# A change to a kernel

A Trainium2 kernel in raw Bass. Each change is traced through the code before it is run; then its result is given, and at the end why.

## The inputs

From the reference program:

~~~python
D_MODEL = 1024
BATCH = 1
SEQ = 512
DEPTH = 1
CHUNK = 64
SGU_BLOCK = 128
D_A = 1024
A_GROUPS = 8
A_GROUP_DIM = D_A // A_GROUPS
D_B = 1024
POOL_WINDOWS = (2, 4, 8, 16)
B_GROUPS = len(POOL_WINDOWS)
B_GROUP_DIM = D_B // B_GROUPS
D_C = 1024
CONV_WIDTH = 3
N_BRANCH = 3
SPLIT_SIZES = (D_A, D_A, D_A, D_B, D_B, D_C, D_C, D_C, D_C, N_BRANCH * D_MODEL)
N_IN = sum(SPLIT_SIZES)
SPLIT_OFFSETS = tuple(int(o) for o in np.cumsum(SPLIT_SIZES)[:-1])
RMS_EPS = 1e-6
LN_EPS = 1e-5
DEPTH_2 = 2
N_EVEN = (DEPTH_2 + 1) // 2
N_ODD = DEPTH_2 // 2
EPS = 1e-6
W_A = 1024
S5_GROUP = 16
S5_GROUPS = W_A // S5_GROUP
S5_STATE = 64
S5_DT_MIN = 1e-3
S5_DT_MAX = 1e-1
W_B = 1024
CONV_K = 31
EV_INNER = W_A + W_B
EV_IN = 2 * W_A + 3 * W_B
GLA_HEADS = 4
GLA_DV = 2048
GLA_DK = GLA_DV // 2
GLA_HK = GLA_DK // GLA_HEADS
GLA_HV = GLA_DV // GLA_HEADS
GLA_LOWRANK = 16
GLA_TAU = 16.0
GLA_CHUNK = 64
OD_IN = 2 * GLA_DK + 2 * GLA_DV + GLA_LOWRANK
_drawn_inputs = setup_inputs
def setup_inputs(seed=0):
    out = dict(first_inputs(seed))
    for name, value in second_inputs(seed + 1).items():
        if name != "x":
            out[name + "_2"] = value
    return out
def setup_inputs(seed=0):
    import zlib
    import numpy as np
    out = dict(_drawn_inputs(seed))
    spreads = {}
    factors = {'sgu_ln_g': 4.017,
     'sgu_ln_b': 8.0,
     'sgu_b': 3.22,
     'pool_b': 8.0,
     'conv_b': 8.0,
     's5_lambda_re_2': 200.0,
     's5_b_glu_2': 8.0,
     'conv_ln_b_2': 3.204,
     's5_lambda_im_2': 28.376,
     's5_log_dt_2': 30.528,
     's5_b_re_2': 38.88,
     's5_b_im_2': 39.656,
     's5_c_re_2': 39.024,
     's5_c_im_2': 38.84}
    for name, (base, spread) in spreads.items():
        noise = np.random.default_rng([zlib.crc32(name.encode()), seed]).standard_normal(out[name].shape)
        drawn = base * np.exp(spread * noise) if base else spread * noise
        out[name] = __import__('jax').numpy.asarray(drawn.astype(out[name].dtype))
    for name, factor in factors.items():
        out[name] = (out[name] * factor).astype(out[name].dtype)
    return out
~~~

## The kernel

This version passes the check below. Parts that the changes do not touch are left out, as marked.

~~~python
from contextlib import ExitStack
import numpy as np
import concourse.bass as bass
from concourse import mybir
F32 = mybir.dt.float32
F32R = mybir.dt.float32r
U32 = mybir.dt.uint32
ALU = mybir.AluOpType
ACT = mybir.ActivationFunctionType
P = 128
SEQ = 512
D = 1024
KT = D // P
# ... lines 14 to 27 left out
T4 = 4
NCH = SEQ // T4
# ... lines 30 to 33 left out
PAIRS = D // (2 * S5_GROUP)
# ... lines 35 to 52 left out
def _add(name, chunks=0, side=0, a=0, d=0, lo=None):
    JOBS.append((name, chunks, side, a, d, lo))
# ... lines 55 to 64 left out
for _i in range(4):
# ... lines 66 to 68 left out
for _i in range(2):
    _add(f"k.{_i}", side=1, a=4)
for _i in range(2):
    _add(f"sgu.{_i}", side=1, d=4)
# ... lines 73 to 75 left out
for _i in range(2):
    _add(f"pool.{_i}", side=1, d=4)
# ... lines 78 to 86 left out
_add("u_t.0", side=4, lo=("h", 20))
_add("u_t.1", side=4, lo=("h", 24))
_add("b_val.0", 4, 0, 4)
_add("b_gate.0", 4, 0, 4)
_section("a_in", a=4)
for _u in range(2):
    _add(f"s5_t.{_u}", side=1, a=4)
for _i in range(4):
    _add(f"s5_z.{_i}", side=1, a=4)
_add("b_val.1", 4, 0, 4)
_add("b_gate.1", 4, 0, 4)
# ... lines 98 to 106 stand in the diff
_add("var", a=1)
_add("ev_a.1", 4, 0, 4)
_section("pw", d=4)
_section("ev_b", d=4)
_add("u2_t.0", side=4, lo=("h", 44))
_add("u2_t.1", side=4, lo=("h", 48))
_add("lr", a=1)
NAMES = [j[0] for j in JOBS]
# ... lines 115 to 120 left out
def side_after(name, k=0):
    i = NAMES.index(name)
    return _sum(2, i) + (k if k else JOBS[i][2])
def act_after(name, k=0):
    i = NAMES.index(name)
    return _sum(3, i) + (k if k else JOBS[i][3])
# ... lines 127 to 140 left out
    before = 16 * (N_STATIC // RING) + 32
# ... lines 142 to 148 left out
    def inc(self, instruction):
        instruction.then_inc(self.sem, 1)
        self.n += 1
        return self.n
    def wait(self, n=None):
        self.eng.wait_ge(self.sem, self.base + (self.n if n is None else n))
def three_branch_s5_gla_kernel(nc, a, out):
    ctx = ExitStack()
    with ctx:
# ... lines 158 to 171 left out
        def put(name, where, shape, dt=F32, skip=0):
            return nc.alloc_sbuf_tensor_at(name, [P, *shape], dt, offset=at[where] + skip, align_bytes=4)
# ... lines 174 to 176 left out
        HH = put("HH", "HH", [KT, SEQ], F32R)
        HL = put("HL", "HL", [KT, SEQ], F32R)
        YH = put("YH", "YH", [KT, SEQ], F32R)
        YL = put("YL", "YL", [KT, SEQ], F32R)
# ... lines 181 to 185 left out
        CH = put("CH", "R1", [KT, PPAD + SEQ])
        U = put("U", "R2", [KT, SEQ])
        X = put("X", "R3", [TT, D])
        WIN = put("WIN", "R3", [3, PPAD + SEQ])
# ... lines 190 to 196 left out
        PW = put("PW", "R6", [4, 2, 256])
        FROW = put("FROW", "R6", [D])
        PR = put("PR", "R6", [3, P])
        GRE = put("GRE", "YH", [PAIRS, 5, S5_GROUP])
        GNI = put("GNI", "YH", [PAIRS, 5, S5_GROUP], skip=10240)
        TM = put("TM", "YH", [PAIRS, 64], skip=20480)
        CRAW = put("CRAW", "YH", [2, 4, P], skip=28672)
        KS = put("KS", "YH", [PAIRS // 2, T4, S5_GROUP], skip=28672)
        WST = put("WST", "R4", [2, PAIRS, T4, S5_GROUP])
        BRAW = put("BRAW", "R5", [2, PAIRS, S5_GROUP], skip=12288)
        WTS = put("WTS", "R3", [2, PAIRS, 64])
        PT = put("PT", "R3", [2, PAIRS, S5_GROUP])
        DT2 = put("DT2", "R3", [PAIRS, 64], skip=4096)
        LS = put("LS", "R6", [20, PAIRS], skip=1536)
# ... lines 211 to 216 left out
        ST2 = put("ST2", "PRM", [2, PAIRS])
        STAT = put("STAT", "SMALL", [4, 4], skip=272)
        BNA = put("BNA", "SMALL", [4, 2], skip=336)
        EPS = put("EPS", "SMALL", [2], skip=368)
        BNS = put("BNS", "R6", [TT, 2, 6])
        CP = put("CP", "R1", [KT, CPAD + SEQ])
        UT = put("UT", "R2", [PAIRS, NCH])
# ... lines 224 to 230 stand in the diff
        BZ = put("BZ", "R5", [KT, SEQ])
        XN2 = put("XN2", "R5", [TT, D])
        MU = put("MU", "R6", [SEQ])
        RS = put("RS", "R6", [SEQ])
        ONES = put("ONES", "R6", [P], skip=2048)
        GLUV = put("GLUV", "R6", [2, NC], skip=4096)
        GATEV = put("GATEV", "R4", [2, NC])
        SQ = put("SQ", "R3", [KT, SEQ])
        TAB = put("TAB", "R6", [2, PAIRS, SEG_CH])
        LAM64 = put("LAM64", "R6", [3, PAIRS], skip=4096)
        Q0 = put("Q0", "R6", [2, PAIRS, SEG_CH // 2], skip=4608)
        SEG1 = put("SEG1", "R5", [2, PAIRS, SEG])
        SEG2 = put("SEG2", "R5", [2, PAIRS, SEG], skip=2048)
        SEGV = put("SEGV", "R5", [2, 2, PAIRS - PP, SEG], skip=4096)
# ... lines 245 to 251 stand in the diff
        BC = put("BC", "R1", [2, SEQ], skip=8192)
        ET = put("ET", "R1", [2, SEQ], skip=12288)
        LWR = put("LWR", "R4", [KT, LOWRANK], skip=8192)
        LWH = put("LWH", "R4", [KT, P], F32R)
        LWL = put("LWL", "R4", [KT, P], F32R, skip=4096)
        QD = put("QD", "R4", [2, SEQ])
        KE = put("KE", "R4", [2, SEQ], skip=4096)
        KD1 = put("KD1", "R4", [2, TT, CHUNK], skip=8192)
        KTK = put("KTK", "R4", [TT, 2, P], skip=12288)
        PROW1 = put("PROW1", "R4", [D])
        V2 = put("V2", "R5", [TT, HV])
        RR = put("RR", "R5", [4, SEQ], skip=8192)
        ATS = put("ATS", "R6", [TT, P])
        CMASK = put("CMASK", "R6", [P], skip=2048)
        SMASK = put("SMASK", "R6", [2 * SEQ], skip=2560)
        GU = put("GU", "R6", [HK], skip=6656)
# ... lines 268 to 270 left out
        OH = put("OH", "YH", [4, SEQ], F32R)
        OL = put("OL", "YH", [4, SEQ], F32R, skip=8192)
        ST = put("ST", "YL", [2, 2, HV])
        ON = put("ON", "YL", [TT, HV], skip=8192)
        KX = put("KX", "YL", [2, SEQ], skip=8192)
        QX = put("QX", "YL", [2, SEQ], skip=12288)
        PS = ctx.enter_context(nc.psum_tensor("PS", [P, 8, NC], F32))
        def bank(name, m):
            return PS[:, 4 * (NAMES.index(name) % 2) + m, :]
        d_wt = nc.dram_tensor("d_wt", [P, 2, PAIRS, P], F32, kind="Internal").ap()
        d_g = nc.dram_tensor("d_g", [P, 2, PAIRS, P], F32, kind="Internal").ap()
        d_tm = nc.dram_tensor("d_tm", [P, PAIRS, P], F32, kind="Internal").ap()
        d_x1 = nc.dram_tensor("d_x1", [SEQ, D], F32, kind="Internal").ap()
        w_loaded = [sem(f"w_loaded{i}") for i in range(RING)]
        w_hi, w_lo, weights_used = sem("w_hi"), sem("w_lo"), sem("weights_used")
        banks_act, banks_dve, side_done = sem("banks_act"), sem("banks_dve"), sem("side_done")
        act_seq, dve_seq, pool_seq = sem("act_seq"), sem("dve_seq"), sem("pool_seq")
        h_hi, h_lo, y_hi, y_lo = sem("h_hi"), sem("h_lo"), sem("y_hi"), sem("y_lo")
        x_in, prm_in, lam_in, c_in, b_in, sg_in, ln_in, d_in, bs_in = (sem(n) for n in (
            "x_in_unused", "prm_in", "lam_in", "c_in", "b_in", "sg_in", "ln_in", "d_in", "bs_in"))
        pw_in, x_again, frow_in, wt_in, vt_in, t6_in, x1_out, x1_in, prow0_in = (sem(n) for n in (
# ... lines 292 to 309 left out
        states, conv_done = sem("states"), sem("conv_done")
        dve_states = sem("dve_states")
        carried, fixed_pool, fixed_dve = sem("carried"), sem("fixed_pool"), sem("fixed_dve")
# ... lines 313 to 330 left out
        def col(name, kt, n=1):
# ... lines 332 to 346 left out
        def _(sp):
# ... lines 348 to 353 left out
            for name, n in rows:
                src = a[name][0] if name == "conv_w" else a[name]
                sp.dma_start(PR[r0:r0 + 8 * n, 0, :], src.rearrange("k (r p) -> (k r) p", p=P)).then_inc(prm_in, 16)
# ... lines 357 to 361 left out
            def halves_out(dst, src, which):
                for g in range(2):
                    half = slice(64 * g, 64 * g + 64)
                    sp.dma_start(dst[half, :, half], src(half)).then_inc(which, 16)
            def chunk(n, src, first=False):
# ... lines 367 to 369 left out
                sp.dma_start(WR[:, slot, :, :], src.rearrange("(k p) n -> p k n", p=P)).then_inc(w_loaded[slot], 16)
            def c_tables():
                for i, name in enumerate(("s5_c_re_2", "s5_c_im_2")):
                    src = a[name][0].rearrange("(t r g) p n -> r g p t n", r=8, g=2)
                    for r in range(8):
                        for g in range(2):
                            sp.dma_start(CRAW[16 * r:16 * r + 16, i, :, 64 * g:64 * g + 64], src[r, g]).then_inc(c_in, 16)
# ... lines 377 to 410 left out
            sp.wait_ge(banks_act, act_after("w_t.3"))
# ... lines 412 to 417 left out
            sp.wait_ge(side_done, side_after("sgu.1"))
# ... lines 419 to 427 left out
            sp.wait_ge(side_done, side_after("pool.1"))
            sp.dma_start(FROW[:, :], a["final_g"].rearrange("(o n) -> o n", o=1).broadcast_to([P, D])).then_inc(frow_in, 16)
# ... lines 430 to 440 left out
            sp.wait_ge(zeros_out, 16 * 10)
            sp.wait_ge(m_acc, 16)
            for ri in range(2):
                sp.dma_start(WT[ri][:, :, :].rearrange("p r n -> p (r n)"), d_wt[:, ri].rearrange("p r n -> p (r n)")).then_inc(wt_in, 16)
            section("a_in", ev_in, EV_IN["a_in"])
            unit("b_val.1", ev_in, EV_IN["b_val"] + NC)
            unit("b_gate.1", ev_in, EV_IN["b_gate"] + NC)
            sp.wait_ge(side_done, side_after("s5_z.3"))
            def vt_in_half(i):
                sp.dma_start(VT[i][:, :, :, :].rearrange("p r g n -> p r (g n)"),
                             d_g[:, :, 16 * i:16 * i + 16, :].rearrange("p r g n -> p r (g n)")).then_inc(vt_in, 16)
            def t6_in_half(i):
                sp.dma_start(T6[i][:, :, :].rearrange("p g n -> p (g n)"),
                             d_tm[:, 16 * i:16 * i + 16, :].rearrange("p g n -> p (g n)")).then_inc(t6_in, 16)
            vt_in_half(0)
            t6_in_half(0)
# ... lines 457 to 467 stand in the diff
            sp.wait_ge(sq_used, KT)
            sp.dma_start(X1[:, :, :], tokens(d_x1)).then_inc(x1_in, 16)
            sp.wait_ge(ya_final, 8)
            sp.dma_start(LWR[:, :, :], a["od_w_in_2"][0][:, 6 * D:6 * D + LOWRANK].rearrange("(k p) n -> p k n", p=P)).then_inc(lw_in, 16)
            section("pw", a["conv_w_pw_2"][0], 0)
            section("ev_b", ev_out[D:2 * D, :], 0)
            sp.wait_ge(weights_used, used_after("pw.1"))
            sp.dma_start(PROW0[:, :], a["norm_post_2"][0:1, :].broadcast_to([P, D])).then_inc(prow0_in, 16)
            od_in, od_out = a["od_w_in_2"][0], a["od_w_out_2"][0]
            def head_chunk(n, j, pieces):
                sp.wait_ge(w_lo, n + (j - RING + 1))
                for c0, width, src in pieces:
                    sp.dma_start(WR[:, j % RING, :, c0:c0 + width],
                                 src.rearrange("(k p) n -> p k n", p=P)).then_inc(w_loaded[j % RING], 16)
# ... lines 482 to 509 left out
            sp.dma_start(PROW1[:, :], a["norm_post_2"][1:2, :].broadcast_to([P, D])).then_inc(prow1_in, 16)
# ... lines 511 to 515 left out
        def _(pool):
# ... lines 517 to 613 left out
            pool.wait_ge(banks_act, act_after("c_t"))
# ... lines 615 to 631 left out
            pool.wait_ge(side_done, side_after("w_t.3"))
            for ri in range(2):
                pool.tensor_copy(WST[:, ri, :, 0:T4 - 1, :],
                                 WST[:, ri, :, T4 - 1:T4, :].to_broadcast([P, PAIRS, T4 - 1, S5_GROUP])).then_inc(pool_rep, 1)
            pool.wait_ge(side_done, side_after("sgu.1"))
# ... lines 637 to 662 left out
            pool.wait_ge(banks_act, act_after("s5_z.3"))
# ... lines 664 to 697 left out
            for n, (b, ri) in enumerate(FIX_POOL):
                for q in range(2):
# ... lines 700 to 703 left out
                    if q and n in (FIX_HALF - 1, len(FIX_POOL) - 1):
                        o.then_inc(fixed_pool, 1)
                        pool.wait_ge(fixed_pool, 1 + (n > FIX_HALF))
# ... lines 707 to 725 left out
        def _(act):
# ... lines 727 to 734 left out
            def split(count=4):
                for n in range(state["chunk"], min(state["chunk"] + count, N_STATIC)):
# ... lines 737 to 739 left out
                    act.activation(WH[:, n % RING, :, :], WR[:, n % RING, :, :], ACT.Copy).then_inc(w_hi, 1)
                state["chunk"] = min(state["chunk"] + count, N_STATIC)
            def rms_tile(x, t, junk, sq, std):
                act.activation(junk, x, ACT.Square, accum_out=STAT[:, 0, t:t + 1]).then_inc(sq, 1)
                act.wait_ge(sq, t + 1)
                act.activation(STAT[:, 1, t:t + 1], STAT[:, 0, t:t + 1], ACT.Sqrt, scale=1.0 / D, bias=EPS[:, 0:1]).then_inc(std, 1)
            def turned(job, kt0, vec, before=None):
                for m in range(4):
                    act.wait_ge(side_done, side_after(job, m + 1))
                    act.activation(HH[:, kt0 + m, :], bank(job, m), ACT.Copy, scale=col(vec, kt0 + m)).then_inc(h_hi, 1)
            def hsplit(n, j0, count, value):
                for j in range(j0, j0 + count):
                    act.wait_ge(w_loaded[j % RING], value)
                    act.wait_ge(weights_used, n + (j - RING + 1))
                    act.activation(WH[:, j % RING, :, :], WR[:, j % RING, :, :], ACT.Copy).then_inc(w_hi, 1)
            def evac(job, outs, func, waits=None, inc=banks_act, **kw):
                act.wait_ge(weights_used if job in UNITS else side_done,
                            used_after(job) if job in UNITS else side_after(job))
                for m, o in enumerate(outs):
                    if waits:
                        waits(m)
                    extra = {k: v(m) for k, v in kw.items()}
                    act.activation(o, bank(job, m), func, **extra).then_inc(inc, 1)
            def via_tmp(job, func, to=TMP, **kw):
                act.wait_ge(weights_used, used_after(job))
                for m in range(4):
# ... lines 766 to 768 left out
                    act.activation(to[:, state["hi"] % 2, :], bank(job, m), func, **extra).then_inc(banks_act, 1)
                    state["hi"] += 1
            def y_halves(ready, count, src, kts):
                for kt in kts:
                    act.wait_ge(ready, count(kt))
                    act.activation(YH[:, kt, :], src(kt), ACT.Copy).then_inc(y_hi, 1)
# ... lines 775 to 778 left out
            act.wait_ge(side_done, side_after("params"))
            for i, n in enumerate((116, 128, 120)):
                act.activation(PRM[:, 128 * i:128 * i + n], bank("params", i)[:, 0:n], ACT.Copy).then_inc(banks_act, 1)
            act.wait_ge(banks_act, act_after("params"))
# ... lines 783 to 786 left out
            for i, name in enumerate(("sgu_ln_g", "sgu_ln_b")):
                act.dma_start(LNROWS[:, i, :], a[name].broadcast_to([P, D])).then_inc(ln_in, 16)
            act.dma_start(SGW[:, :, :], a["sgu_w"][0].rearrange("g i j -> i g j")).then_inc(sg_in, 16)
            act.dma_start(SGB[:, :, :].rearrange("p g i -> p (g i)"),
                          a["sgu_b"].rearrange("o g i -> o (g i)").broadcast_to([P, D])).then_inc(bs_in, 16)
# ... lines 792 to 797 left out
            def v_free(m):
                act.wait_ge(side_done, side_after("h_t.1"))
            split()
            evac("a_v.0", [V[:, m, 0:NC] for m in range(4)], ACT.Gelu_apprx_tanh, waits=v_free)
            split()
            evac("a_v.1", [V[:, m, NC:D] for m in range(4)], ACT.Gelu_apprx_tanh)
            act.wait_ge(side_done, side_after("c_t"))
            act.activation(GRE[:, :, 0, :], bank("c_t", 0).rearrange("p (r q) -> p r q", q=S5_GROUP), ACT.Copy).then_inc(banks_act, 1)
            act.activation(GNI[:, :, 0, :], bank("c_t", 1).rearrange("p (r q) -> p r q", q=S5_GROUP), ACT.Copy,
                           scale=-1.0).then_inc(banks_act, 1)
# ... lines 808 to 819 left out
            for i in range(4):
                act.wait_ge(side_done, side_after(f"w_t.{i}"))
                for ri in range(2):
                    act.activation(WTS[0:64, ri, 8 * i:8 * i + 8, :],
                                   bank(f"w_t.{i}", 2 * ri)[0:64, :].rearrange("p (r n) -> p r n", r=8),
                                   ACT.Copy).then_inc(banks_act, 1)
            for m in range(2):
                if not m:
                    act.wait_ge(side_done, side_after("sgu_t"))
                act.activation(SGWT[:, 4 * m:4 * m + 4, :], bank("sgu_t", m).rearrange("p (g i) -> p g i", g=4),
                               ACT.Copy).then_inc(banks_act, 1)
# ... lines 831 to 835 left out
            for i in range(2):
                act.wait_ge(side_done, side_after(f"k.{i}"))
                if i:
                    act.wait_ge(lagged, 1)
                for m in range(4):
                    half, r0 = slice(64 * (m % 2), 64 * (m % 2) + 64), 8 * (m // 2)
                    act.activation(KS[half, r0:r0 + 8, :, :], bank(f"k.{i}", m)[half, :].rearrange("p (r l q) -> p r l q", r=8, l=T4),
                                   ACT.Copy).then_inc(banks_act, 1)
# ... lines 844 to 865 left out
            act.wait_ge(y_lo, 16)
# ... lines 867 to 890 left out
            for u in range(2):
                for kt in range(4 * u, 4 * u + 4):
                    act.wait_ge(m_acc, 8 + kt + 1)
                    act.activation(HH[:, kt, :], M[:, kt, :], ACT.Copy).then_inc(h_hi, 1)
# ... lines 895 to 912 left out
            for u in range(2):
# ... lines 914 to 917 left out
                for j in range(T4):
                    act.activation(AS[:, u, :, j, :], bank(f"a_in.{u}", j).rearrange("p (g q) -> p g q", q=S5_GROUP),
                                   ACT.Copy).then_inc(banks_act, 1)
            for u in range(2):
                evac(f"s5_t.{u}", [UT[:, 16 * u + 4 * m:16 * u + 4 * m + 4, :].rearrange("p r c -> p (r c)")
                                   for m in range(4)], ACT.Copy)
            for i in range(4):
                act.wait_ge(side_done, side_after(f"s5_z.{i}"))
                for m in range(4):
                    r0 = 8 * i + 4 * (m % 2)
                    act.activation(S[:, m // 2, r0:r0 + 4, 1:NCH],
                                   bank(f"s5_z.{i}", m).rearrange("p (r c) -> p r c", c=NCH)[:, :, 0:NCH - 1],
                                   ACT.Copy).then_inc(banks_act, 1)
            split()
            evac("b_val.1", [CP[:, 4 + m, CPAD:] for m in range(4)], ACT.Copy)
            split()
            via_tmp("b_gate.1", ACT.Sigmoid, GATEV)
            split()
            act.wait_ge(tmp_free, 24)
            evac("a_z2.0", [AZ[:, m, :] for m in range(4)], ACT.Silu)
            split()
            evac("a_z2.1", [AZ[:, 4 + m, :] for m in range(4)], ACT.Silu)
            split()
# ... lines 941 to 951 stand in the diff
                                   ACT.Gelu_apprx_tanh).then_inc(banks_act, 1)
# ... lines 953 to 960 stand in the diff
                    act.activation(HH[:, kt, :], YA[:, kt, :], ACT.Copy).then_inc(h_hi, 1)
            split()
            via_tmp("glu.0", ACT.Sigmoid, GLUV, bias=lambda m: col("b_glu", m))
            split()
            ya_halves(range(4))
            via_tmp("glu.1", ACT.Sigmoid, GLUV, bias=lambda m: col("b_glu", 4 + m))
            ya_halves(range(4, 8))
            for kt in range(KT):
# ... lines 969 to 972 left out
            evac("ev_a.0", [YO[:, m, 0:NC] for m in range(4)], ACT.Copy)
            act.wait_ge(sq_used, KT)
            act.activation(RS[:, :], bank("var", 0), ACT.Sqrt, bias=EPS[:, 0:1]).then_inc(banks_act, 1)
            for kt in range(KT):
                act.wait_ge(z_norm, kt + 1)
                act.activation(CP[:, kt, CPAD:], CP[:, kt, CPAD:], ACT.Silu, scale=col("ln_g2", kt),
                               bias=col("ln_b2", kt)).then_inc(z_act, 1)
                act.wait_ge(z_act, kt + 1)
                act.activation(YH[:, kt, :], CP[:, kt, CPAD:], ACT.Copy).then_inc(y_hi, 1)
            split()
            evac("ev_a.1", [YO[:, m, NC:D] for m in range(4)], ACT.Copy)
            split()
            for u in range(2):
                if u:
                    split()
                for m in range(4):
                    kt = 4 * u + m
                    act.wait_ge(banks_dve, dve_after(f"pw.{u}", m + 1))
                    act.activation(HH[:, kt, :], BZ[:, kt, :], ACT.Copy).then_inc(h_hi, 1)
# ... lines 992 to 1008 left out
            act.activation(LWH[:, :, 0:LOWRANK], LWR[:, :, :], ACT.Copy).then_inc(lw_hi, 1)
            act.wait_ge(gla_consts, 1)
            act.wait_ge(lr_out, 1)
            act.activation(LR[0:LOWRANK, :], PS[0:LOWRANK, 0, :], ACT.Copy).then_inc(banks_act, 1)
            A, B = [PS[:, m, :] for m in range(4)], [PS[:, 4 + m, :] for m in range(4)]
            def qk_out(n, banks):
                act.wait_ge(weights_used, n)
                for m in range(4):
                    act.activation(QK[:, m, :], banks[m], ACT.Copy).then_inc(qk_copied, 1)
            qk_out(N_STATIC + 4, B)
            junk = [KE[:, 0, :], KE[:, 1, :], QD[:, 0, :], QD[:, 1, :]]
            def head(h, last):
# ... lines 1021 to 1043 left out
                for m in range(4):
                    act.activation(V2[:, m, :], A[m], ACT.Copy).then_inc(v_copied, 1)
# ... lines 1046 to 1048 left out
                for m in range(4):
                    act.activation(RR[:, m, :], B[m], ACT.Silu).then_inc(r_copied, 1)
                act.wait_ge(kt_out, h + 1)
                for m in range(2):
                    act.activation(KTK[:, 2 * m:2 * m + 2, :, :].rearrange("p t k n -> p (t k n)"),
                                   A[m], ACT.Copy).then_inc(kt_copied, 1)
# ... lines 1055 to 1064 left out
                for m in range(4):
                    act.wait_ge(o_f, h * 4 + (m + 1))
                    act.activation(OH[:, m, :], RR[:, m, :], ACT.Copy).then_inc(o_hi, 1)
# ... lines 1068 to 1077 left out
        def _(dve):
            seq = Order(dve, dve_seq)
            state = {"chunk": 0, "via": 0}
            def split(count=4):
                for n in range(state["chunk"], min(state["chunk"] + count, N_STATIC)):
                    s = n % RING
                    dve.wait_ge(w_hi, n + 1)
                    dve.tensor_tensor(WL[:, s, :, :], WR[:, s, :, :], WH[:, s, :, :].bitcast(F32),
                                      ALU.subtract).then_inc(w_lo, 1)
                state["chunk"] = min(state["chunk"] + count, N_STATIC)
            def done(job):
                dve.wait_ge(weights_used if job in UNITS else side_done,
# ... lines 1090 to 1101 left out
            def turned(job, kt0, vec, version):
                for m in range(4):
                    kt = kt0 + m
                    dve.wait_ge(h_hi, 8 * version + kt + 1)
                    dve.scalar_tensor_tensor(HL[:, kt, :], bank(job, m), col(vec, kt), HH[:, kt, :].bitcast(F32),
                                             ALU.mult, ALU.subtract).then_inc(h_lo, 1)
            def hsplit(n, j0, count):
                for j in range(j0, j0 + count):
                    s = j % RING
                    dve.wait_ge(w_hi, n + (j + 1))
                    dve.tensor_tensor(WL[:, s, :, :], WR[:, s, :, :], WH[:, s, :, :].bitcast(F32),
                                      ALU.subtract).then_inc(w_lo, 1)
            def y_low(version, src, kts):
                for kt in kts:
                    dve.wait_ge(y_hi, 8 * version + kt + 1)
                    dve.tensor_tensor(YL[:, kt, :], src(kt), YH[:, kt, :].bitcast(F32), ALU.subtract).then_inc(y_lo, 1)
            def h_low(version, src, kts):
                for kt in kts:
                    dve.wait_ge(h_hi, 8 * version + kt + 1)
                    dve.tensor_tensor(HL[:, kt, :], src(kt), HH[:, kt, :].bitcast(F32), ALU.subtract).then_inc(h_lo, 1)
            def times_tmp(dsts, src=TMP):
                for i, (job, m, d) in enumerate(dsts):
                    dve.wait_ge(banks_act, act_after(job, m + 1))
                    dve.tensor_tensor(d, d, src[:, state["via"] % 2, :], ALU.mult).then_inc(tmp_free, 1)
# ... lines 1126 to 1130 left out
            dve.wait_ge(banks_act, act_after("params"))
# ... lines 1132 to 1140 left out
            for t in range(TT):
                dve.wait_ge(banks_act, act_after("a_v.1", t + 1))
# ... lines 1143 to 1171 left out
            for i in range(2):
                dve.wait_ge(banks_act, act_after(f"k.{i}"))
# ... lines 1174 to 1203 left out
            def windows(k):
                w = POOL_WINDOWS[k]
                for kt in (2 * k, 2 * k + 1):
                    dve.wait_ge(banks_act, act_after(f"b_p.{kt // 4}", kt % 4 + 1))
                    src, step = CH[:, kt, :], 1
                    slot = 0
                    while step < w:
                        seq.inc(dve.tensor_tensor(WIN[:, slot, PPAD:], src[:, PPAD:], src[:, PPAD - step:PPAD - step + SEQ], ALU.add))
                        src, slot, step = WIN[:, slot, :], slot ^ 1, 2 * step
# ... lines 1213 to 1236 left out
            for i in range(2):
                done(f"pool.{i}")
                for m in range(4):
# ... lines 1240 to 1245 left out
                    if m == 0:
                        dve.wait_ge(banks_act, act_after(f"b_z.{i}"))
# ... lines 1248 to 1266 left out
            dve.wait_ge(banks_act, act_after("g1.1"))
# ... lines 1268 to 1271 left out
            for u in range(2):
                split()
                done(f"c_c.{u}")
                dve.wait_ge(banks_act, act_after(f"c_h.{u}"))
# ... lines 1276 to 1278 left out
                dve.wait_ge(side_done, side_after("pool.1"))
# ... lines 1280 to 1305 left out
            dve.wait_ge(banks_act, act_after("g2.1"))
# ... lines 1307 to 1316 left out
            for t in range(TT):
                tile_done("w_out.1", t, 0)
                dve.tensor_tensor(X[:, t, NC:D], bank("w_out.1", t), X[:, t, NC:D], ALU.add).then_inc(banks_dve, 1)
# ... lines 1320 to 1342 left out
            def step_ops():
# ... lines 1344 to 1347 left out
                dve.wait_ge(banks_act, act_after("s5_z.3"))
# ... lines 1349 to 1375 left out
            def convolve(n, steps=None):
                for kt, k, s in todo[conv["i"]:conv["i"] + n]:
                    w = PRM[:, 8 * (VEC_CONV + k) + kt:8 * (VEC_CONV + k) + kt + 1]
                    if k == 0:
                        if kt >= 2:
                            dve.wait_ge(conv_done, kt - 1)
                        conv[s] = seq.inc(dve.tensor_scalar(TMP[:, s, :], CP[:, kt, 0:SEQ], w, col("conv_b_2", kt), ALU.mult, ALU.add))
                    else:
                        seq.wait(conv[s])
                        last = k == CONV_K - 1
                        o = dve.scalar_tensor_tensor(CP[:, kt, CPAD:] if last else TMP[:, s, :], CP[:, kt, k:k + SEQ], w,
                                                     TMP[:, s, :], ALU.mult, ALU.add)
                        if last:
                            o.then_inc(conv_done, 1)
                        else:
                            conv[s] = seq.inc(o)
                    conv["i"] += 1
                    if steps:
                        next(steps, None)
            dve.wait_ge(tmp_free, 20)
            dve.wait_ge(m_acc, 16)
            def split_convolve(n, steps=None):
                for q in range(4):
                    convolve(n // 4, steps)
# ... lines 1400 to 1402 left out
            convolve(44)
# ... lines 1404 to 1414 left out
            for n, (b, ri) in enumerate(FIX_DVE):
                for q in range(2):
                    fix, into, by, end, op = correction(b, ri, q, 1)
                    seq.wait()
                    seq.inc(dve.tensor_tensor(fix, by, end, ALU.mult))
                    seq.wait()
                    o = dve.tensor_tensor(into, into, fix, op)
                    if q and n in (FIX_HALF - 1, len(FIX_DVE) - 1):
                        o.then_inc(fixed_dve, 1)
                        dve.wait_ge(fixed_dve, 1 + (n > FIX_HALF))
# ... lines 1425 to 1440 stand in the diff
            convolve(len(todo))
            for u in range(2):
                if u:
                    split()
                    h_low(3, lambda kt: YA[:, kt, :], range(4))
                times_tmp([(f"glu.{u}", m, YA[:, 4 * u + m, :]) for m in range(4)], GLUV)
                for m in range(4):
                    dve.wait_ge(tmp_free, 24 + 4 * u + m + 1)
                    kt = 4 * u + m
                    if kt == 0:
                        dve.wait_ge(banks_act, act_after("a_z2.1"))
                    dve.tensor_tensor(YA[:, kt, :], YA[:, kt, :], AZ[:, kt, :], ALU.mult).then_inc(ya_final, 1)
            h_low(3, lambda kt: YA[:, kt, :], range(4, 8))
# ... lines 1454 to 1457 left out
            for kt in range(KT):
                dve.tensor_tensor(CP[:, kt, CPAD:], CP[:, kt, CPAD:], MU[:, :], ALU.subtract).then_inc(z_cent, 1)
            split()
            dve.wait_ge(banks_act, act_after("var"))
# ... lines 1462 to 1469 left out
            for u in range(2):
# ... lines 1471 to 1473 left out
                if u == 0:
                    dve.wait_ge(banks_act, act_after("b_z2.1"))
# ... lines 1476 to 1484 left out
            dve.wait_ge(banks_act, act_after("ev_a.1"))
# ... lines 1486 to 1494 left out
            for t in range(TT):
                tile_done("ev_b.1", t, TT - 1)
                dve.tensor_tensor(YO[:, t, NC:D], bank("ev_b.1", t), YO[:, t, NC:D], ALU.add).then_inc(banks_dve, 1)
# ... lines 1498 to 1512 left out
            dve.tensor_tensor(LWL[:, :, 0:LOWRANK], LWR[:, :, :], LWH[:, :, 0:LOWRANK].bitcast(F32), ALU.subtract).then_inc(lw_lo, 1)
# ... lines 1514 to 1519 left out
            def head(h, last):
# ... lines 1521 to 1523 left out
                for m in range(2):
                    dve.wait_ge(e_abs, h * 2 + (m + 1))
                    dve.scalar_tensor_tensor(ET[:, m, :], B[m], 0.0, ET[:, m, :], ALU.min, ALU.subtract).then_inc(g_read, 1)
# ... lines 1527 to 1536 left out
                dve.tensor_tensor(KX[:, :, :].rearrange("p k (c t) -> p (k c) t", t=CHUNK),
                                  b4[:, :, CHUNK - 1:CHUNK].to_broadcast([P, 2 * GCH, CHUNK]), b4, ALU.subtract).then_inc(g_scan, 1)
# ... lines 1539 to 1600 left out
                for m in range(4):
                    dve.wait_ge(o_hi, h * 4 + (m + 1))
                    dve.tensor_tensor(OL[:, m, :], RR[:, m, :], OH[:, m, :].bitcast(F32), ALU.subtract).then_inc(o_lo, 1)
# ... lines 1604 to 1627 left out
        def _(pe):
            state = {"n": 0}
            def free(name, skip=True):
# ... lines 1631 to 1634 left out
                if _sum(3, i - 1):
                    pe.wait_ge(banks_act, _sum(3, i - 1))
                if _sum(4, i - 1):
                    pe.wait_ge(banks_dve, _sum(4, i - 1))
                if prev[5]:
                    pe.wait_ge(h_lo if prev[5][0] == "h" else y_lo, prev[5][1])
# ... lines 1641 to 1692 left out
            def run(names, acts, r):
# ... lines 1694 to 1700 left out
                for p in prev:
                    if p:
                        pe.wait_ge(h_lo if p[0] == "h" else y_lo, p[1])
                with pe.Fori(0, len(names)) as s:
                    for u in range(2):
                        if need[u][0]:
                            pe.wait_ge(banks_act, s * da + need[u][0])
# ... lines 1708 to 1711 left out
            def turn(job, srcs, sem_=None):
                free(job)
                for m, four in enumerate(srcs):
                    for t, (src, wait) in enumerate(four):
                        if wait:
                            wait()
                        mm = pe.transpose(bank(job, m)[:, t * P:(t + 1) * P], src, ident[:, :])
                    mm.then_inc(side_done, 1)
            def turn_tokens(job, x, kt0, s):
                turn(job, [[(x[:, t, (kt0 + m) * P:(kt0 + m + 1) * P], lambda t=t: pe.wait_ge(s, t + 1)) for t in range(TT)]
# ... lines 1722 to 1726 left out
            mm.then_inc(side_done, 1)
# ... lines 1728 to 1735 left out
            mm.then_inc(side_done, 1)
# ... lines 1737 to 1739 left out
            for i in range(4):
# ... lines 1741 to 1748 left out
                mm.then_inc(side_done, 1)
# ... lines 1750 to 1753 left out
            mm.then_inc(side_done, 1)
# ... lines 1755 to 1757 left out
            for i in range(2):
                free(f"k.{i}")
                for r in range(8):
                    for m in range(4):
                        oc, g = 2 * i + m // 2, m % 2
                        pr, half = 8 * oc + r, slice(64 * g, 64 * g + 64)
# ... lines 1764 to 1768 left out
                mm.then_inc(side_done, 1)
            pe.wait_ge(v_done, 4)
            for i in range(2):
                free(f"sgu.{i}")
                if i == 0:
                    pe.wait_ge(banks_act, act_after("sgu_t"))
# ... lines 1775 to 1779 left out
                mm.then_inc(side_done, 1)
# ... lines 1781 to 1784 left out
            for i in range(2):
# ... lines 1786 to 1793 left out
                mm.then_inc(side_done, 1)
# ... lines 1795 to 1808 left out
            for u in range(2):
                pe.wait_ge(banks_act, act_after(f"a_in.{u}"))
                free(f"s5_t.{u}")
                for m in range(4):
                    for r in range(4):
                        pr = 4 * m + r
                        mm = pe.transpose(bank(f"s5_t.{u}", m)[:, r * P:(r + 1) * P],
                                          AS[:, u, 2 * pr:2 * pr + 2, :, :].rearrange("c g j q -> c (g j q)"), ident[:, :])
                mm.then_inc(side_done, 1)
            pe.wait_ge(wt_in, 32)
            for i in range(4):
                free(f"s5_z.{i}")
                pe.wait_ge(banks_act, act_after("s5_t.0" if i < 2 else "s5_t.1"))
                for m in range(4):
                    for r in range(4):
                        pr = 8 * i + 4 * (m % 2) + r
                        mm = pe.matmul(bank(f"s5_z.{i}", m)[:, r * P:(r + 1) * P], WT[m // 2][:, pr, :], UT[:, pr, :],
                                       start=True, stop=True)
                mm.then_inc(side_done, 1)
            section("b_val", H, ready(h_lo, 2), units=(1,))
            section("b_gate", H, ready(h_lo, 2), units=(1,))
            section("a_z2", H, ready(h_lo, 2))
            section("b_z2", H, ready(h_lo, 2))
            for i in range(2):
                free(f"s5_y.{i}")
                pe.wait_ge(fixed_pool, i + 1)
                pe.wait_ge(fixed_dve, i + 1)
                pe.wait_ge(t6_in, 16 * (i + 1))
                pe.wait_ge(vt_in, 16 * (i + 1))
                for r in range(PAIRS // 2):
                    pr = 16 * i + r
                    o = bank(f"s5_y.{i}", r // 4)[:, (r % 4) * P:(r % 4 + 1) * P]
# ... lines 1841 to 1850 stand in the diff
            free("mean")
            for kt in range(KT):
                mm = pe.matmul(bank("mean", 0), ONES[:, :], CP[:, kt, CPAD:], start=(kt == 0), stop=(kt == KT - 1))
            mm.then_inc(side_done, 1)
            section("ev_a", H, ready(h_lo, 3), rows=True, units=(0,))
            free("var")
            for kt in range(KT):
                pe.wait_ge(z_sq, kt + 1)
# ... lines 1859 to 1861 left out
            section("pw", Y, ready(y_lo, 4))
# ... lines 1863 to 1871 left out
            for kt in range(KT):
                for i, (wi, ai) in enumerate(halves):
                    mm = pe.matmul(A[0], (LWH, LWL)[wi][:, kt, :], (HH, HL)[ai][:, kt, :],
# ... lines 1875 to 1877 left out
            pe.wait_ge(banks_act, act_after("lr"))
# ... lines 1879 to 1964 left out
~~~

## The check

Each version is built for the chip and then run in the instruction-level simulator with its race detector on. The run must end, and the outputs must be finite and agree with the reference within bounds. A version can fail by a data race, a semaphore race, a deadlock, NaN or inf, wrong values, a read of memory that it has not written, or a refusal by the build. The simulator fills memory that was never written with NaN and refuses most reads of bytes that still belong to an earlier tile. The race detector takes semaphore waits and drains, with what follows from them, as order. Queue order serves between TensorE's matmuls and transposes, except in the row-tile case below; on another engine it does not order a compute instruction's write after an earlier compute instruction's read, whatever the distance. It also counts as data races, when nothing orders them, two engines on one PSUM bank and 32-partition quadrant, reads included; two matmuls from different row tiles of one tiling mode into one bank and quadrant; and two Pool instructions in which different Q7 cores both read or both write the same 16 partitions, the cores being counted from each operand's start partition. A wait on an engine's compute instruction covers its earlier compute instructions. Most reads of SBUF or PSUM bytes last written under another tensor's name are refused, padding included.

## Change 1, to the kernel above

~~~diff
--- before.py
+++ after.py
@@ -98,9 +98,9 @@
 _section("a_z2", a=4)
 _section("b_z2", a=4)
 for _i in range(2):
-    _add(f"s5_y.{_i}", side=1, a=4)
+    _add(f"s5_y.{_i}", side=4, a=4)
 for _i in range(2):
-    _add(f"y_t.{_i}", side=4, lo=("y", 8 * 3 + 4 * (_i + 1)))
+    _add(f"y_t.{_i}", side=4, a=4, lo=("y", 8 * 3 + 4 * (_i + 1)))
 _section("glu", a=4)
 _add("mean", side=1, d=1)
 _add("ev_a.0", 4, 0, 4)
@@ -224,7 +224,7 @@
         YA = put("YA", "R2", [KT, SEQ])
         WT = [put("WT_re", "R3", [PAIRS, P]), put("WT_im", "R5", [PAIRS, P])]
         VT = [put("VT_0", "R3", [2, PAIRS // 2, P]), put("VT_1", "HL", [2, PAIRS // 2, P])]
-        T6 = [put("T6_0", "R5", [PAIRS // 2, P], skip=8192), put("T6_1", "R6", [PAIRS // 2, P])]
+        T6 = [put("T6_0", "R5", [PAIRS // 2, P], skip=8192), put("T6_1", "HH", [PAIRS // 2, P])]
         X1 = put("X1", "R3", [TT, D])
         AS = put("AS", "R4", [2, 32, T4, S5_GROUP])
         AZ = put("AZ", "R4", [KT, SEQ])
@@ -245,7 +245,7 @@
         FIX = put("FIX", "R6", [2, FB, SEG - 1, SEG_CH - 1], skip=4608)
         PROW0 = put("PROW0", "YL", [D])
         S = put("S", "YH", [2, PAIRS, NCH])
-        YT = put("YT", "HH", [T4, D])
+        YT = put("YT", "R3", [T4, D])
         YO = put("YO", "R2", [TT, D])
         YO2 = put("YO2", "R2", [TT, D])
         QK = put("QK", "R1", [4, SEQ])
@@ -457,11 +457,9 @@
             section("a_z2", ev_in, EV_IN["a_z2"])
             section("b_z2", ev_in, EV_IN["b_z2"])
             unit("glu.0", a["s5_w_glu_2"][0], 0)
-            sp.wait_ge(fixed_pool, 2)
-            sp.wait_ge(fixed_dve, 2)
-            t6_in_half(1)
             sp.wait_ge(weights_used, used_after("b_z2.1"))
             vt_in_half(1)
+            t6_in_half(1)
             unit("glu.1", a["s5_w_glu_2"][0], NC)
             ev_out = a["ev_w_out_2"][0]
             section("ev_a", ev_out[0:D, :], 0)
@@ -941,11 +939,12 @@
             split()
             act.wait_ge(carried, 1)
             evac("b_z2.0", [BZ[:, m, :] for m in range(4)], ACT.Silu)
-            act.wait_ge(side_done, side_after("s5_y.0"))
-            evac("b_z2.1", [BZ[:, 4 + m, :] for m in range(4)], ACT.Silu)
+            for m in range(4):
+                act.wait_ge(side_done, side_after("s5_y.0", m + 1))
+                act.activation(BZ[:, 4 + m, :], bank("b_z2.1", m), ACT.Silu).then_inc(banks_act, 1)
             for i in range(2):
-                act.wait_ge(side_done, side_after(f"s5_y.{i}"))
-                for m in range(4):
+                for m in range(4):
+                    act.wait_ge(side_done, side_after(f"s5_y.{i}", m + 1) if i else side_after("s5_y.0"))
                     kt = 4 * i + m
                     dst = YT[:, :, kt * P:(kt + 1) * P].rearrange("c t (x q) -> c x t q", q=S5_GROUP)
                     act.activation(dst, bank(f"s5_y.{i}", m).rearrange("p (x t q) -> p x t q", x=8, t=T4),
@@ -953,8 +952,9 @@
             for i in range(2):
                 for m in range(4):
                     act.wait_ge(side_done, side_after(f"y_t.{i}", m + 1))
-                    act.activation(YH[:, 4 * i + m, :].rearrange("p (c t) -> p t c", t=T4),
-                                   bank(f"y_t.{i}", m).rearrange("p (t c) -> p t c", t=T4), ACT.Copy).then_inc(y_hi, 1)
+                    src = bank(f"y_t.{i}", m).rearrange("p (t c) -> p t c", t=T4)
+                    act.activation(YA[:, 4 * i + m, :].rearrange("p (c t) -> p t c", t=T4), src, ACT.Copy).then_inc(banks_act, 1)
+                    act.activation(YH[:, 4 * i + m, :].rearrange("p (c t) -> p t c", t=T4), src, ACT.Copy).then_inc(y_hi, 1)
             def ya_halves(kts):
                 for kt in kts:
                     act.wait_ge(ya_final, kt + 1)
@@ -1425,16 +1425,13 @@
                     else:
                         seq.inc(o)
             split()
-            convolve(46)
+            convolve(34)
             for i in range(2):
                 for m in range(4):
                     kt = 4 * i + m
+                    dve.wait_ge(banks_act, act_after(f"y_t.{i}", m + 1))
                     dve.wait_ge(y_hi, 24 + kt + 1)
-                    src = bank(f"y_t.{i}", m).rearrange("p (t c) -> p t c", t=T4)
-                    seq.inc(dve.tensor_copy(YA[:, kt, :].rearrange("p (c t) -> p t c", t=T4), src))
-                    dve.tensor_tensor(YL[:, kt, :].rearrange("p (c t) -> p t c", t=T4), src,
-                                      YH[:, kt, :].bitcast(F32).rearrange("p (c t) -> p t c", t=T4), ALU.subtract).then_inc(y_lo, 1)
-            dve.wait_ge(side_done, side_after("s5_y.1"))
+                    dve.tensor_tensor(YL[:, kt, :], YA[:, kt, :], YH[:, kt, :].bitcast(F32), ALU.subtract).then_inc(y_lo, 1)
             dve.memset(ONES[:, :], 1.0 / D).then_inc(ones_in, 1)
             seq.wait()
             split_convolve(24)
@@ -1841,10 +1838,12 @@
                     pe.matmul(o, UT[:, pr, :], T6[i][:, r, :], start=True, stop=False)
                     pe.matmul(o, S[:, 0, pr, :], VT[i][:, 0, r, :], start=False, stop=False)
                     mm = pe.matmul(o, S[:, 1, pr, :], VT[i][:, 1, r, :], start=False, stop=True)
-                mm.then_inc(side_done, 1)
+                    if r % 4 == 3:
+                        mm.then_inc(side_done, 1)
             for i in range(2):
-                pe.wait_ge(banks_act, act_after("s5_y.1"))
-                turn(f"y_t.{i}", [[(YT[:, t, (4 * i + m) * P:(4 * i + m + 1) * P], None) for t in range(T4)] for m in range(4)])
+                turn(f"y_t.{i}", [[(YT[:, t, (4 * i + m) * P:(4 * i + m + 1) * P],
+                                    lambda m=m: pe.wait_ge(banks_act, act_after(f"s5_y.{i}", m + 1))) for t in range(T4)]
+                                  for m in range(4)])
             section("glu", Y, ready(y_lo, 3))
             pe.wait_ge(ones_in, 1)
             pe.wait_ge(conv_done, 8)
~~~

### Trace

1. Hunks in order.
- Jobs: `s5_y` goes to `side=4`; `y_t` gains `a=4` (semaphores `side_done`, `banks_act`).
- `T6_1` moves from R6 to HH; `YT` moves from HH to R3.
- SP drops its `fixed_pool` and `fixed_dve` waits. `t6_in_half(1)` now follows the `b_z2.1` wait and `vt_in_half(1)`.
- ACT empties `b_z2.1` and `s5_y.1` bank by bank. It writes YA as well as YH from `y_t`.
- DVE: `convolve(46)` becomes 34, the YA copies go, YL is computed from YA, and the `s5_y.1` wait before ONES goes.
- PE: `side_done` every fourth r; `y_t` waits per bank.

2. Counts. `if r % 4 == 3` inside `range(PAIRS // 2)` = 16 trips fires at r = 3, 7, 11 and 15, so four increments per job, matching `side=4`. In `y_t`, `turn` already increments four times. ACT now adds one `banks_act` per m, eight in all, matching `a=4` twice. ACT order is b_z2.0, b_z2.1, s5_y, y_t, glu, the job order, so `act_after` values are met in sequence. The counts agree.

3. `b_z2.1` is read after `side_after("s5_y.0", m + 1)`. Is T6_0 still being read where BZ is written? T6_0 lies at R5+8192, 512 bytes per r. BZ tile 4+m starts at 8192+2048m and covers r = 4m to 4m+3. For m = 0 that is r 0..3, released at r = 3; for m = 3, r 12..15, released at r = 15. Exact fit. The dropped `weights_used` wait is covered, because the s5_y matmuls follow b_z2.1's on PE and the Trainium skill's TensorE page says matmuls complete in program order.

4. Could PE be stuck waiting for this evacuation? `free("s5_y.0")` uses `_sum(3, i - 1)`, which stops at job i-2, b_z2.0. ACT empties that before it waits on s5_y.0. `free("s5_y.1")` needs b_z2.1 emptied, which needs only s5_y.0. No cycle.

5. YT in R3: [4, 1024] fp32 is 16384 bytes, the same as VT_0 and X there. VT_0 is read by s5_y.0 through r = 15. For i = 0 ACT waits the full `side_after("s5_y.0")` for every m, so no VT_0 read remains. For i = 1 the wait is later still, and s5_y.1 reads VT_1 in HL. WT_re was read by s5_z, earlier on PE. TMP's placement is left out, but it is live across the convolution while VT_0 fills those same bytes, so it cannot share them.

6. Next writers of R3: SQ, then X1 after `sq_used`. SQ's writer is left out. Both ACT and DVE must pass `y_t.1` first: ACT by its side waits, DVE by `act_after("y_t.1", 4)`. The last YT reads on PE are then complete.

7. T6_1 in HH: 16*128*4 = 8192 bytes within 16384. The DMA waits `used_after("b_z2.1")`, the last H unit before s5_y. Earlier DVE reads of HH produced the `h_lo` that PE waited for. PE reads T6_1 after `t6_in` >= 32. The next HH writer is `ya_halves`, gated by `ya_final`, which follows glu on PE. All eight HH tiles are rewritten under HH before ev_a reads them. No stale name is read.

8. The removed SP waits on `fixed_*` protected TAB and FIX bytes in R6 from the T6_1 load. No load goes to R6 there any more. PE keeps its own `fixed_pool` and `fixed_dve` waits, so S is complete before its reads. Later SP transfers have their own gates: `sq_used` for X1, `ya_final` for LWR.

9. Does `t6_in` >= 16 for s5_y.0 become ambiguous with half 1 in flight? The Trainium skill's DMA page warns that two transfers sharing a semaphore can fill each other's count. Half 1 could already be issued before that PE wait in the old order. `vt_in` also has this form, with the very same `b_z2.1` gate, in a version that passed. The hazard on silicon is not disproved by the printed lines, but the change brings no form of increment that the check has not already accepted. This stays a small residual risk.

10. ONES at R6+2048 was guarded by `side_after("s5_y.1")`. Is the memset now early against TAB or FIX reads by Pool? DVE has waited `banks_act` for y_t.1; ACT waited for PE's y_t.1; PE passed `fixed_pool` 2 and `fixed_dve` 2 before s5_y.1. This chain orders Pool's corrections and DVE's own earlier reads before the memset. GLUV at 4096 is written by ACT after the same chain.

11. YA in R2 overlaps UT. ACT's first YA write waits `side_after("y_t.0", 1)`, after s5_y.1, the last UT reader. YH and YL overlap S; S reads are also over by then. YA holds all 512 columns per kt: (c t) covers 128 by 4. DVE's YL read waits for both `banks_act` and `y_hi`. The `times_tmp` product on YA waits for glu's `banks_act`, a later ACT increment.

12. PSUM during y_t. PE writes bank m+1 while ACT reads bank m: separate banks. DVE no longer reads them. For glu.0 over y_t.0's banks, ACT's second read increments only `y_hi`; is it covered? The job keeps `lo=("y", 28)`, and `free` waits `y_lo` for `prev`. `y_lo` 28 implies `y_hi` 28, past both reads. The s5_y to y_t reuse goes through `free`, and s5_y.1's bank m is read while PE writes m+1.

13. y_t inputs. `YT[:, t, (4i+m)P...]` for every t comes from one ACT write, bank m of s5_y.i. The lambda waits `act_after(f"s5_y.{i}", m + 1)`, with m bound by `m=m`, and is called inside `turn` in the same trip of i, so i and m are right. First trip m = 0: `free("y_t.0")` has waited for all of s5_y.0. Last trip, i = 1, m = 3: fourth s5_y.1 write.

14. DVE convolution: 34 steps instead of 46 leaves more for `convolve(len(todo))`, whose slice ends at the list's end. Each step waits `conv[s]`, and k == 0 waits `conv_done`, so the position of the cut is immaterial. `seq.wait()` uses the running n, with the removed increments not counted. Operands are legal: ACT reads PSUM and writes fp32 SBUF in the pattern YH already had; the subtraction is SBUF only.

15. Forecast: no fault is found. The riskiest new access is YT written over VT_0 in R3, closed by the full `side_after("s5_y.0")` wait for i = 0. Next is ACT's second PSUM read of y_t, closed by the `y_lo` wait. The remaining doubt is the shared `t6_in`. A pass is expected.

Verdict before the run: it passes the check (chance of passing: 87 in 100).

### Result

The version passed the check.

## Why change 1 passed

A near version failed with a data race:

~~~text
RaceCondition: Single-core race (core 0)
WRITE(T6_104) without proper synchronization with prior op WRITE(S_124) which is Pool instruction #139, but this WRITE is only synchronized with Pool instructions through #138. The current op is SDMA packets on HWDGE queue of SP (qSPDynamicHW) engines 0,1,2,3,4,5,6,7,8,9,10,11,12,13,14,15 (#229 on engine 0).
Prior Instruction I-1669 :  PL Memset wait:S[weights_used]>=120 out=[dt.float32@S_124_set:[[8192, 128], [128, 64]]] mode=Const constant=0  update:S[states]++1
[cut]
~~~

From that version to this one (the hunks that bear on the fault; 4 others are left out):

~~~diff
--- before.py
+++ after.py
@@ -225,5 +225,5 @@
         WT = [put("WT_re", "R3", [PAIRS, P]), put("WT_im", "R5", [PAIRS, P])]
         VT = [put("VT_0", "R3", [2, PAIRS // 2, P]), put("VT_1", "HL", [2, PAIRS // 2, P])]
-        T6 = put("T6", "YL", [PAIRS, P])
+        T6 = [put("T6_0", "R5", [PAIRS // 2, P], skip=8192), put("T6_1", "HH", [PAIRS // 2, P])]
         X1 = put("X1", "R3", [TT, D])
         AS = put("AS", "R4", [2, 32, T4, S5_GROUP])
@@ -450,6 +450,9 @@
                 sp.dma_start(VT[i][:, :, :, :].rearrange("p r g n -> p r (g n)"),
                              d_g[:, :, 16 * i:16 * i + 16, :].rearrange("p r g n -> p r (g n)")).then_inc(vt_in, 16)
+            def t6_in_half(i):
+                sp.dma_start(T6[i][:, :, :].rearrange("p g n -> p (g n)"),
+                             d_tm[:, 16 * i:16 * i + 16, :].rearrange("p g n -> p (g n)")).then_inc(t6_in, 16)
             vt_in_half(0)
-            sp.dma_start(T6[:, :, :].rearrange("p g n -> p (g n)"), d_tm[:, :, :].rearrange("p g n -> p (g n)")).then_inc(t6_in, 16)
+            t6_in_half(0)
             section("a_z2", ev_in, EV_IN["a_z2"])
             section("b_z2", ev_in, EV_IN["b_z2"])
@@ -457,4 +460,5 @@
             sp.wait_ge(weights_used, used_after("b_z2.1"))
             vt_in_half(1)
+            t6_in_half(1)
             unit("glu.1", a["s5_w_glu_2"][0], NC)
             ev_out = a["ev_w_out_2"][0]
@@ -936,8 +940,10 @@
             act.wait_ge(carried, 1)
             evac("b_z2.0", [BZ[:, m, :] for m in range(4)], ACT.Silu)
-            evac("b_z2.1", [BZ[:, 4 + m, :] for m in range(4)], ACT.Silu)
+            for m in range(4):
+                act.wait_ge(side_done, side_after("s5_y.0", m + 1))
+                act.activation(BZ[:, 4 + m, :], bank("b_z2.1", m), ACT.Silu).then_inc(banks_act, 1)
             for i in range(2):
-                act.wait_ge(side_done, side_after(f"s5_y.{i}"))
-                for m in range(4):
+                for m in range(4):
+                    act.wait_ge(side_done, side_after(f"s5_y.{i}", m + 1) if i else side_after("s5_y.0"))
                     kt = 4 * i + m
                     dst = YT[:, :, kt * P:(kt + 1) * P].rearrange("c t (x q) -> c x t q", q=S5_GROUP)
@@ -1826,16 +1831,18 @@
                 pe.wait_ge(fixed_pool, i + 1)
                 pe.wait_ge(fixed_dve, i + 1)
-                pe.wait_ge(t6_in, 16)
+                pe.wait_ge(t6_in, 16 * (i + 1))
                 pe.wait_ge(vt_in, 16 * (i + 1))
                 for r in range(PAIRS // 2):
                     pr = 16 * i + r
                     o = bank(f"s5_y.{i}", r // 4)[:, (r % 4) * P:(r % 4 + 1) * P]
-                    pe.matmul(o, UT[:, pr, :], T6[:, pr, :], start=True, stop=False)
+                    pe.matmul(o, UT[:, pr, :], T6[i][:, r, :], start=True, stop=False)
                     pe.matmul(o, S[:, 0, pr, :], VT[i][:, 0, r, :], start=False, stop=False)
                     mm = pe.matmul(o, S[:, 1, pr, :], VT[i][:, 1, r, :], start=False, stop=True)
-                mm.then_inc(side_done, 1)
+                    if r % 4 == 3:
+                        mm.then_inc(side_done, 1)
             for i in range(2):
-                pe.wait_ge(banks_act, act_after("s5_y.1"))
-                turn(f"y_t.{i}", [[(YT[:, t, (4 * i + m) * P:(4 * i + m + 1) * P], None) for t in range(T4)] for m in range(4)])
+                turn(f"y_t.{i}", [[(YT[:, t, (4 * i + m) * P:(4 * i + m + 1) * P],
+                                    lambda m=m: pe.wait_ge(banks_act, act_after(f"s5_y.{i}", m + 1))) for t in range(T4)]
+                                  for m in range(4)])
             section("glu", Y, ready(y_lo, 3))
             pe.wait_ge(ones_in, 1)
~~~

The easiest place to break is where the S5 local-response matrices land. `S` is `[2, PAIRS, NCH]` fp32, 32768 bytes from YH. YH is 16384 bytes, so S fills it and runs on into YL. The message's pattern `[[8192, 128], [128, 64]]` has 128 partitions of 8192 elements, and in each it names one element in each of S's 64 rows, 128 elements apart. The last 32 of those rows are S's second half.

The near version had `T6 = put("T6", "YL", [PAIRS, P])`, 16384 bytes on S's second half. It was loaded straight after `vt_in_half(0)`. The message names that pair: DMA `WRITE(T6_104)` against Pool's memset of `S_124`, with nothing ordering the DMA after it. A wait for that memset alone would not have been enough, since both tensors are live together: the same s5_y matmuls read both.

The passing version puts `T6_0` in R5 at 8192 and `T6_1` in HH, 8192 bytes each, away from S. T6_0's BZ successor waits `side_after("s5_y.0", m + 1)`, released at r = 3, 7, 11 and 15. T6_1 is issued after `sp.wait_ge(weights_used, used_after("b_z2.1"))`, when HH's last matmul reader before s5_y has finished. `ya_halves` rewrites HH only after `ya_final`.

The deciding rule comes from the check and the message: overlapping bytes written by two agents need an order from semaphore waits or drains, with what follows from them. The before-kernel also kept both halves off S, with T6_0 in R5 and T6_1 in R6. Its `fixed_pool` and `fixed_dve` waits guarded the other tensors in R6.

The trace in hindsight. The forecast was right. Step 7 decided it, with steps 3 and 8: T6_1 is 8192 bytes in HH behind `used_after("b_z2.1")`, and T6_0's 512 bytes per r match BZ's 2048-byte tiles.

Step 14 says "k == 0 waits `conv_done`"; the code waits only `if kt >= 2`, so kt 0 and 1 skip it. The same step says that each step waits `conv[s]`, but the k == 0 branch has no such wait. The cut stays harmless.

Step 5 infers TMP's place from its lifetime, and step 6 leans on a left-out line (SQ's writer). The pass settles those for the checker. It also settles step 9's shared `t6_in` there only. Whether mixed completions could meet the first wait of 16 on the chip is not run.

To carry over. When a streamed operand moves into another tensor's region, compute the full byte span of every tensor live at the same time, including one that runs past its named region, then match the load's wait to the last access of those bytes.
